# Scheduling of the deferred row-maximum transposes in the attention head preparation generator

A Trainium2 kernel in Tile, reviewed for correctness before it was run.

## The reference

~~~python
import math
import jax, jax.numpy as jnp
from jax import lax
import numpy as np
D_MODEL = 1024
BATCH = 1
SEQ = 1024
DEPTH = 2
GRID_W = 64
CTX_LEN = 256
N_EVEN = (DEPTH + 1) // 2
N_ODD = DEPTH // 2
EPS = 1e-6
ADA_CHUNKS = 6
H_A = 8
Q_LORA = 256
KV_LORA = 128
NOPE_DIM = 64
ROPE_DIM = 32
QK_DIM = NOPE_DIM + ROPE_DIM
V_DIM = 64
ROPE_BASE = 10000.0
Q_BLOCK = 128
H_R = 8
DK_R = 64
DV_R = 64
RET_CHUNK = 128
RET_W = H_R * DK_R
MLA_IN = Q_LORA + KV_LORA + ROPE_DIM
IN_WIDTH = MLA_IN + 4 * RET_W
MIX_W = H_A * V_DIM + H_R * DV_R
S5_GROUP = 16
S5_GROUPS = D_MODEL // S5_GROUP
S5_STATE = 64
S5_CHUNK = 128
DT_MIN = 1e-3
DT_MAX = 1e-1
D_FF = 4 * D_MODEL
kernel_name = 'hybrid_mla_retention_s5_dit'
def rmsnorm(x, g):
    xf = x.astype(jnp.float32)
    y = xf * lax.rsqrt(jnp.mean(xf * xf, axis=-1, keepdims=True) + EPS)
    return (y * g.astype(jnp.float32)).astype(x.dtype)
def head_norm(o):
    mu = jnp.mean(o, axis=-1, keepdims=True)
    var = jnp.mean(jnp.square(o - mu), axis=-1, keepdims=True)
    return (o - mu) * lax.rsqrt(var + EPS)
def modulate(h, shift, scale):
    return h * (1 + scale) + shift
def apply_rotary(x, ang):
    half = x.shape[-1] // 2
    cos = jnp.cos(ang)[None, :, None, :].astype(x.dtype)
    sin = jnp.sin(ang)[None, :, None, :].astype(x.dtype)
    x1, x2 = x[..., :half], x[..., half:]
    return jnp.concatenate([x1 * cos - x2 * sin, x1 * sin + x2 * cos], axis=-1)
def axial_angles(n_tok):
    rows = n_tok // GRID_W
    r = jnp.repeat(jnp.arange(rows, dtype=jnp.float32), GRID_W)
    col = jnp.tile(jnp.arange(GRID_W, dtype=jnp.float32), rows)
    nf = ROPE_DIM // 4
    f = ROPE_BASE ** (-jnp.arange(nf, dtype=jnp.float32) / nf)
    return jnp.concatenate([r[:, None] * f, col[:, None] * f], axis=-1)
def retnet_angles(n_tok):
    nf = DK_R // 2
    theta = ROPE_BASE ** (-jnp.arange(nf, dtype=jnp.float32) / nf)
    return jnp.arange(n_tok, dtype=jnp.float32)[:, None] * theta
def squared_relu_mlp(h, w1, w2):
    return jnp.square(jax.nn.relu(h @ w1)) @ w2
def mla_heads(z, q_norm_g, w_uq, kv_norm_g, w_ukv, qn_g, kn_g, ang):
    b, t = z.shape[:2]
    cq = z[..., :Q_LORA]
    ckv = z[..., Q_LORA:Q_LORA + KV_LORA]
    kr = z[..., Q_LORA + KV_LORA:]
    q = (rmsnorm(cq, q_norm_g) @ w_uq).reshape(b, t, H_A, QK_DIM)
    kv = (rmsnorm(ckv, kv_norm_g) @ w_ukv).reshape(b, t, H_A, NOPE_DIM + V_DIM)
    k = jnp.concatenate([kv[..., :NOPE_DIM], jnp.broadcast_to(kr[:, :, None, :], (b, t, H_A, ROPE_DIM))], axis=-1)
    v = kv[..., NOPE_DIM:]
    q = rmsnorm(q, qn_g)
    k = rmsnorm(k, kn_g)
    if ang is not None:
        q = jnp.concatenate([q[..., :NOPE_DIM], apply_rotary(q[..., NOPE_DIM:], ang)], axis=-1)
        k = jnp.concatenate([k[..., :NOPE_DIM], apply_rotary(k[..., NOPE_DIM:], ang)], axis=-1)
    return q, k, v
def attend(q, k, v):
    s = jnp.einsum('bqhd,bkhd->bhqk', q, k).astype(jnp.float32) * (QK_DIM ** -0.5)
    p = jax.nn.softmax(s, axis=-1).astype(v.dtype)
    return jnp.einsum('bhqk,bkhd->bqhd', p, v)
def blocked_attend(q, k, v):
    b, n_tok = q.shape[:2]
    nb = n_tok // Q_BLOCK
    qb = q.reshape(b, nb, Q_BLOCK, H_A, QK_DIM).swapaxes(0, 1)
    o = lax.map(lambda qq: attend(qq, k, v), qb)
    return o.swapaxes(0, 1).reshape(b, n_tok, H_A * V_DIM)
def ret_heads(z, ang):
    b, t = z.shape[:2]
    rq, rk, rv, rg = jnp.split(z, 4, axis=-1)
    rq = rq.reshape(b, t, H_R, DK_R).astype(jnp.float32)
    rk = rk.reshape(b, t, H_R, DK_R).astype(jnp.float32)
    rv = rv.reshape(b, t, H_R, DV_R).astype(jnp.float32)
    if ang is not None:
        rq = apply_rotary(rq, ang)
        rk = apply_rotary(rk, ang)
    return rq, rk * (DK_R ** -0.5), rv, rg
def retention_scan(q, k, v, log_gamma, s0, strict):
    b, t, h, _ = q.shape
    dv = v.shape[-1]
    n = t // RET_CHUNK
    i = jnp.arange(RET_CHUNK, dtype=jnp.float32)
    diff = i[:, None] - i[None, :]
    mask = (diff > 0) if strict else (diff >= 0)
    intra_decay = jnp.where(mask[None], jnp.exp(jnp.where(mask, diff, 0.0)[None] * log_gamma[:, None, None]), 0.0)
    q_decay = jnp.exp((i + 1)[:, None] * log_gamma[None])
    k_decay = jnp.exp((RET_CHUNK - 1 - i)[:, None] * log_gamma[None])
    chunk_decay = jnp.exp(RET_CHUNK * log_gamma)
    def blocks(a):
        return a.reshape(b, n, RET_CHUNK, h, a.shape[-1]).swapaxes(0, 1)
    def step(s, qkv):
        qc, kc, vc = qkv
        scores = jnp.einsum('bihd,bjhd->bhij', qc, kc) * intra_decay
        o = jnp.einsum('bhij,bjhe->bihe', scores, vc) + jnp.einsum('bihd,bhde->bihe', qc, s) * q_decay[None, :, :, None]
        s = s * chunk_decay[None, :, None, None] + jnp.einsum('bjhd,bjhe->bhde', kc * k_decay[None, :, :, None], vc)
        return s, o
    s_final, o = lax.scan(step, s0, (blocks(q), blocks(k), blocks(v)))
    return o.swapaxes(0, 1).reshape(b, t, h, dv), s_final
def ret_out(o, g):
    b, t = o.shape[:2]
    return head_norm(o).reshape(b, t, H_R * DV_R).astype(g.dtype) * jax.nn.silu(g)
def mla_retention_mixer(h_c, h_l, w_in, q_norm_g, w_uq, kv_norm_g, w_ukv, qn_g, kn_g, lg_f_raw, lg_b_raw, w_out, need_ctx):
    b, n_lat = h_l.shape[:2]
    z_c = h_c @ w_in
    z_l = h_l @ w_in
    q_c, k_c, v_c = mla_heads(z_c[..., :MLA_IN], q_norm_g, w_uq, kv_norm_g, w_ukv, qn_g, kn_g, None)
    q_l, k_l, v_l = mla_heads(z_l[..., :MLA_IN], q_norm_g, w_uq, kv_norm_g, w_ukv, qn_g, kn_g, axial_angles(n_lat))
    k_all = jnp.concatenate([k_c, k_l], axis=1)
    v_all = jnp.concatenate([v_c, v_l], axis=1)
    a_l = blocked_attend(q_l, k_all, v_all)
    lg_f = jnp.log1p(-jnp.exp2(lg_f_raw.astype(jnp.float32)))
    lg_b = jnp.log1p(-jnp.exp2(lg_b_raw.astype(jnp.float32)))
    rq_c, rk_c, rv_c, rg_c = ret_heads(z_c[..., MLA_IN:], None)
    rq_l, rk_l, rv_l, rg_l = ret_heads(z_l[..., MLA_IN:], retnet_angles(n_lat))
    zero = jnp.zeros((b, H_R, DK_R, DV_R), jnp.float32)
    o_cf, s_cf = retention_scan(rq_c, rk_c, rv_c, lg_f, zero, False)
    o_cb, s_cb = retention_scan(rq_c[:, ::-1], rk_c[:, ::-1], rv_c[:, ::-1], lg_b, zero, True)
    o_lf, _ = retention_scan(rq_l, rk_l, rv_l, lg_f, s_cf, False)
    o_lb, _ = retention_scan(rq_l[:, ::-1], rk_l[:, ::-1], rv_l[:, ::-1], lg_b, s_cb, True)
    r_l = ret_out(o_lf + o_lb[:, ::-1], rg_l)
    y_l = jnp.concatenate([a_l, r_l.astype(a_l.dtype)], axis=-1) @ w_out
    if need_ctx:
        a_c = attend(q_c, k_c, v_c).reshape(b, h_c.shape[1], H_A * V_DIM)
        r_c = ret_out(o_cf + o_cb[:, ::-1], rg_c)
        y_c = jnp.concatenate([a_c, r_c.astype(a_c.dtype)], axis=-1) @ w_out
    else:
        y_c = None
    return y_c, y_l
def s5_discretize(a_re, a_im, b_re, b_im, c_re, c_im, log_dt):
    f = lambda t: t.astype(jnp.float32)
    a = lax.complex(f(a_re), f(a_im))
    dt = jnp.exp(f(log_dt))[:, None]
    a_bar = jnp.exp(dt * a)
    b_bar = ((a_bar - 1) / a)[..., None] * lax.complex(f(b_re), f(b_im))
    c_mat = lax.complex(f(c_re), f(c_im))
    return a_bar, b_bar, c_mat
def _affine_compose(e1, e2):
    a1, b1 = e1
    a2, b2 = e2
    return a1 * a2, a2 * b1 + b2
def s5_scan(u, a_bar, b_bar, c_mat, x0):
    b, t = u.shape[:2]
    n = t // S5_CHUNK
    ub = u.reshape(b, n, S5_CHUNK, S5_GROUPS, S5_GROUP).swapaxes(0, 1)
    def step(x, u_blk):
        bu = jnp.einsum('btgh,gph->btgp', u_blk.astype(jnp.complex64), b_bar)
        bu = bu.at[:, 0].add(a_bar * x)
        a = jnp.broadcast_to(a_bar, bu.shape)
        _, xs = lax.associative_scan(_affine_compose, (a, bu), axis=1)
        y = jnp.einsum('btgp,ghp->btgh', xs, c_mat).real
        return xs[:, -1], y
    x_final, ys = lax.scan(step, x0, ub)
    return ys.swapaxes(0, 1).reshape(b, t, S5_GROUPS, S5_GROUP), x_final
def s5_out(y, u, d_skip, w_glu, dtype):
    b, t = u.shape[:2]
    y = (y + d_skip.astype(jnp.float32).reshape(S5_GROUPS, S5_GROUP) * u).reshape(b, t, D_MODEL)
    z = jax.nn.gelu(y).astype(dtype) @ w_glu
    za, zb = jnp.split(z, 2, axis=-1)
    return za * jax.nn.sigmoid(zb)
def s5_mixer(h_c, h_l, p_f, p_b, d_skip, w_glu, need_ctx):
    ab_f, bb_f, c_f = s5_discretize(*p_f)
    ab_b, bb_b, c_b = s5_discretize(*p_b)
    b = h_l.shape[0]
    u_c = h_c.astype(jnp.float32).reshape(b, h_c.shape[1], S5_GROUPS, S5_GROUP)
    u_l = h_l.astype(jnp.float32).reshape(b, h_l.shape[1], S5_GROUPS, S5_GROUP)
    x0 = jnp.zeros((b, S5_GROUPS, S5_STATE), jnp.complex64)
    y_cf, x_cf = s5_scan(u_c, ab_f, bb_f, c_f, x0)
    y_cb, x_cb = s5_scan(u_c[:, ::-1], ab_b, bb_b, c_b, x0)
    y_lf, _ = s5_scan(u_l, ab_f, bb_f, c_f, x_cf)
    y_lb, _ = s5_scan(u_l[:, ::-1], ab_b, bb_b, c_b, x_cb)
    out_l = s5_out(y_lf + y_lb[:, ::-1], u_l, d_skip, w_glu, h_l.dtype)
    out_c = s5_out(y_cf + y_cb[:, ::-1], u_c, d_skip, w_glu, h_c.dtype) if need_ctx else None
    return out_c, out_l
def setup_inputs(seed: int = 0) -> dict:
    key = jax.random.key(seed)
    ks = iter(jax.random.split(key, 48))
    f32 = jnp.float32
    def nrm(shape, scale=1.0):
        return jax.random.normal(next(ks), shape, f32) * scale
    def gain(shape):
        return 1.0 + nrm(shape, 0.02)
    D = D_MODEL
    G, P, Hg = S5_GROUPS, S5_STATE, S5_GROUP
    n_idx = jnp.arange(P, dtype=f32)
    decay_init = -(5.0 + jnp.arange(H_R, dtype=f32))
    inputs = {
        'x': nrm((BATCH, SEQ, D)),
        'c': nrm((BATCH, D)),
        'ctx': nrm((BATCH, CTX_LEN, D)),
        'c_ctx': nrm((D,)),
        'ada_w': nrm((DEPTH, D, ADA_CHUNKS * D), 0.5 * D ** -0.5),
        'ada_b': nrm((DEPTH, ADA_CHUNKS * D), 0.02),
        'norm1_g': gain((DEPTH, D)),
        'norm2_g': gain((DEPTH, D)),
        'mlp_w1': nrm((DEPTH, D, D_FF), D ** -0.5),
        'mlp_w2': nrm((DEPTH, D_FF, D), D_FF ** -0.5),
        'w_in': nrm((N_EVEN, D, IN_WIDTH), D ** -0.5),
        'mla_q_norm_g': gain((N_EVEN, Q_LORA)),
        'mla_w_uq': nrm((N_EVEN, Q_LORA, H_A * QK_DIM), Q_LORA ** -0.5),
        'mla_kv_norm_g': gain((N_EVEN, KV_LORA)),
        'mla_w_ukv': nrm((N_EVEN, KV_LORA, H_A * (NOPE_DIM + V_DIM)), KV_LORA ** -0.5),
        'mla_qn_g': gain((N_EVEN, QK_DIM)),
        'mla_kn_g': gain((N_EVEN, QK_DIM)),
        'ret_lg_f': decay_init + nrm((N_EVEN, H_R), 0.1),
        'ret_lg_b': decay_init + nrm((N_EVEN, H_R), 0.1),
        'w_out': nrm((N_EVEN, MIX_W, D), MIX_W ** -0.5),
    }
    for d in ('f', 'b'):
        inputs['s5_a_re_' + d] = -0.5 + nrm((N_ODD, G, P), 0.01)
        inputs['s5_a_im_' + d] = jnp.pi * n_idx + nrm((N_ODD, G, P), 0.01)
        inputs['s5_b_re_' + d] = nrm((N_ODD, G, P, Hg), (2 * Hg) ** -0.5)
        inputs['s5_b_im_' + d] = nrm((N_ODD, G, P, Hg), (2 * Hg) ** -0.5)
        inputs['s5_c_re_' + d] = nrm((N_ODD, G, Hg, P), P ** -0.5)
        inputs['s5_c_im_' + d] = nrm((N_ODD, G, Hg, P), P ** -0.5)
        inputs['s5_log_dt_' + d] = math.log(DT_MIN) + jax.random.uniform(next(ks), (N_ODD, G), f32) * (math.log(DT_MAX) - math.log(DT_MIN))
    inputs['s5_d'] = nrm((N_ODD, D))
    inputs['s5_w_glu'] = nrm((N_ODD, D, 2 * D), D ** -0.5)
    return inputs
def reference(x, c, ctx, c_ctx, ada_w, ada_b, norm1_g, norm2_g, mlp_w1, mlp_w2, w_in, mla_q_norm_g, mla_w_uq, mla_kv_norm_g, mla_w_ukv, mla_qn_g, mla_kn_g, ret_lg_f, ret_lg_b, w_out, s5_a_re_f, s5_a_im_f, s5_b_re_f, s5_b_im_f, s5_c_re_f, s5_c_im_f, s5_log_dt_f, s5_a_re_b, s5_a_im_b, s5_b_re_b, s5_b_im_b, s5_c_re_b, s5_c_im_b, s5_log_dt_b, s5_d, s5_w_glu):
    xc = ctx
    b = x.shape[0]
    for l in range(DEPTH):
        need_ctx = l < DEPTH - 1
        mod_l = (jax.nn.silu(c) @ ada_w[l] + ada_b[l]).reshape(b, ADA_CHUNKS, 1, D_MODEL)
        mod_c = (jax.nn.silu(c_ctx) @ ada_w[l] + ada_b[l]).reshape(ADA_CHUNKS, D_MODEL)
        h_l = modulate(rmsnorm(x, norm1_g[l]), mod_l[:, 0], mod_l[:, 1])
        h_c = modulate(rmsnorm(xc, norm1_g[l]), mod_c[0], mod_c[1])
        if l % 2 == 0:
            e = l // 2
            o_c, o_l = mla_retention_mixer(h_c, h_l, w_in[e], mla_q_norm_g[e], mla_w_uq[e], mla_kv_norm_g[e], mla_w_ukv[e], mla_qn_g[e], mla_kn_g[e], ret_lg_f[e], ret_lg_b[e], w_out[e], need_ctx)
        else:
            o = l // 2
            p_f = (s5_a_re_f[o], s5_a_im_f[o], s5_b_re_f[o], s5_b_im_f[o], s5_c_re_f[o], s5_c_im_f[o], s5_log_dt_f[o])
            p_b = (s5_a_re_b[o], s5_a_im_b[o], s5_b_re_b[o], s5_b_im_b[o], s5_c_re_b[o], s5_c_im_b[o], s5_log_dt_b[o])
            o_c, o_l = s5_mixer(h_c, h_l, p_f, p_b, s5_d[o], s5_w_glu[o], need_ctx)
        x = x + mod_l[:, 2] * o_l
        h_l = modulate(rmsnorm(x, norm2_g[l]), mod_l[:, 3], mod_l[:, 4])
        x = x + mod_l[:, 5] * squared_relu_mlp(h_l, mlp_w1[l], mlp_w2[l])
        if need_ctx:
            xc = xc + mod_c[2] * o_c
            h_c = modulate(rmsnorm(xc, norm2_g[l]), mod_c[3], mod_c[4])
            xc = xc + mod_c[5] * squared_relu_mlp(h_c, mlp_w1[l], mlp_w2[l])
    return x
_drawn_inputs = setup_inputs
def setup_inputs(seed=0):
    import zlib
    import numpy as np
    out = dict(_drawn_inputs(seed))
    spreads = {}
    factors = {'norm1_g': 8.0,
     'norm2_g': 4.486,
     'mla_q_norm_g': 8.0,
     'mla_w_uq': 3.048,
     'mla_kv_norm_g': 8.0,
     'mla_qn_g': 8.0,
     'mla_kn_g': 8.0,
     's5_a_re_f': 64.0,
     's5_a_im_f': 37.344,
     's5_b_re_f': 48.672,
     's5_b_im_f': 56.36,
     's5_c_re_f': 50.52,
     's5_c_im_f': 52.552,
     's5_log_dt_f': 49.232,
     's5_a_re_b': 64.0,
     's5_a_im_b': 40.36,
     's5_b_re_b': 54.992,
     's5_b_im_b': 56.168,
     's5_c_re_b': 55.08,
     's5_c_im_b': 56.488,
     's5_log_dt_b': 50.496}
    for name, (base, spread) in spreads.items():
        noise = np.random.default_rng([zlib.crc32(name.encode()), seed]).standard_normal(out[name].shape)
        drawn = base * np.exp(spread * noise) if base else spread * noise
        out[name] = __import__('jax').numpy.asarray(drawn.astype(out[name].dtype))
    for name, factor in factors.items():
        out[name] = (out[name] * factor).astype(out[name].dtype)
    return out
~~~

## The kernel before

This version passed the check below.

Parts that the change does not touch are left out, as marked.

~~~python
import math
from contextlib import ExitStack
import numpy as np
import concourse.bass as bass
import concourse.tile as tile
from concourse import mybir
F32 = mybir.dt.float32
F32R = mybir.dt.float32r
I32 = mybir.dt.int32
AF = mybir.ActivationFunctionType
ALU = mybir.AluOpType
AX = mybir.AxisListType
PSUM = bass.MemoryType.PSUM
DRAM = bass.MemoryType.DRAM
P = 128
T = 1280
NL = 1024
KT = 8
NT = 10
EPS = 1e-6
MAGIC = 12582912.0
NW = 14
RA = 0.07
RB = 0.14
BLOCKS = ((0, 512), (512, 512), (1024, 256))
class Stat:
    def __init__(self, net, x, tmp):
        self.net, self.x, self.tmp, self.b = net, x, tmp, []
    def add(self, kt):
        net, nc = self.net, self.net.nc
        sq = self.tmp.tile([P, 512], F32, tag="nt", name="sq", bufs=3) if kt else self.tmp.tile(
# ... lines 32 to 40 left out
class Net:
# ... lines 42 to 46 left out
    def pool(self, stack, name, side="left", bufs=1):
        return stack.enter_context(self.tc.tile_pool(name=name, bufs=bufs, side=side, reuse_waits="tile"))
    def bank(self, tag="b"):
        return self.psum.tile([P, 512], F32, tag=tag, name=tag, bufs={"b": 6, "z": 2}[tag])
# ... lines 51 to 65 left out
    def setup(self):
        nc, I, top = self.nc, self.I, self.top
        self.psum = top.enter_context(self.tc.tile_pool(name="psum", bufs=8, space=PSUM))
        self.dram = top.enter_context(self.tc.tile_pool(name="dram", bufs=1, space=DRAM))
        self.const = c = self.pool(top, "const")
        self.ident = c.tile([P, P], F32, name="ident")
        nc.sync.dma_start(self.ident, I["ident"])
        self.ones = c.tile([P, P], F32, name="ones")
        nc.vector.memset(self.ones, 1.0)
        self.eps = c.tile([P, 1], F32, name="eps")
        nc.vector.memset(self.eps, EPS)
        self.M = c.tile([P, 2, 6, KT, 2], F32, name="mods")
        self.bias = c.tile([P, 2, 6, KT], F32, name="adab")
        nc.scalar.dma_start(self.bias, I["adab"])
        self.ng = c.tile([P, 2, 2, KT], F32, name="normg")
        nc.scalar.dma_start(self.ng, I["normg"])
        self.GS = c.tile([P, 2, 2, KT, 2], F32, name="gs")
        self.sc = c.tile([P, KT, 2], F32, name="silc")
# ... lines 84 to 114 left out
    def ada_start(self, p, wk):
        nc, I = self.nc, self.I
        ct = p.tile([P, KT, 2], F32, name="ct")
        nc.sync.dma_start(ct, I["cT"])
        nc.scalar.activation(self.sc, ct, AF.Silu)
        self.scd = self.dram.tile([2, 1024], F32, name="scd")
# ... lines 121 to 123 left out
        for k in range(2):
            c = wk.tile([P, 512], F32R, tag="t5", name="cs").rearrange("p (k n) -> p k n", n=P)
# ... lines 126 to 131 left out
    def ada_first(self, p, wk, cs):
        nc, I = self.nc, self.I
        b = [self.bank() for _ in range(4)]
        for kt in range(KT):
            for q in range(4):
                w = self.atile(name="w")
                nc.sync.dma_start(w, I["adaw"][kt * P:(kt + 1) * P, q * 512:(q + 1) * 512])
                wh = wk.tile([P, 512], F32R, tag="t5", name="wh")
                wl = wk.tile([P, 512], F32R, tag="t5", name="wl")
# ... lines 141 to 145 left out
        for q in range(4):
            rows = wk.tile([P, 512], F32, tag="t5", name="rows")[0:4]
# ... lines 148 to 151 left out
        tc = p.tile([P, 16, 4], F32, name="tc")
# ... lines 153 to 187 left out
    def rows(self, parts, n):
# ... lines 189 to 194 left out
        c = self.const.tile([P, 4], F32, tag="rsc", name="rsc", bufs=2)[:, 0:n // P]
# ... lines 196 to 203 left out
    def norm(self, l, w, s, x, n, o, tmp, b=None):
        nc = self.nc
        as_x = (lambda t: t[:, :n]) if len(x(0).shape) == 2 else (lambda t: t.rearrange("p (t c) -> p t c", c=P))
        if b is None:
            acc = tmp.tile([P, 512], F32, tag="nrs", name="acc", bufs=1)
            nc.scalar.activation(as_x(acc), x(0), AF.Square)
            for kt in range(1, KT):
                sq = tmp.tile([P, 512], F32, tag="nt", name="sq", bufs=3)
# ... lines 212 to 219 left out
        for kt in range(KT):
            u = tmp.tile([P, 512], F32, tag="nt", name="u", bufs=3)
# ... lines 222 to 226 left out
    def norm_in(self, s, x, hl, n, wk, early):
        nc = self.nc
        t5 = lambda name: wk.tile([P, 512], F32, tag="t5", name=name)[:, :n]
# ... lines 230 to 272 left out
    def act_tiles(self, name):
# ... lines 274 to 277 left out
        def get(kt, t0, n):
            for bi, (b0, bn) in enumerate(BLOCKS):
                if b0 <= t0 and t0 + n <= b0 + bn:
                    return tuple(x[:, t0 - b0:t0 - b0 + n] for x in d[bi, kt])
        return alloc, get
    def atile(self, n=512, dt=F32, name="at"):
        return self.act.tile([P, n], dt, tag=f"a{n}", name=name, bufs=(4 if n == 512 else 2) * KT)
    def ret_tables(self, p, tmp, wk):
        nc, I = self.nc, self.I
        v = nc.vector
        raw = tmp.tile([8, 2], F32, name="rraw")
        nc.gpsimd.dma_start(raw, I["lgc"])
        nn = tmp.tile([8, 129], F32, name="rn")
        nc.gpsimd.dma_start(nn, I["iota"][0:8, 0:129])
        two = tmp.tile([8, 2], F32, name="two")
        v.memset(two, 2.0)
        y = tmp.tile([8, 2], F32, name="ry")
        nc.gpsimd.tensor_tensor(y, two, raw, ALU.pow)
        u = tmp.tile([8, 2], F32, name="ru")
        v.tensor_scalar(u, y, -1.0, 1.0, ALU.mult, ALU.add)
        e = tmp.tile([8, 2], F32, name="re")
        v.tensor_scalar(e, u, -1.0, 1.0, ALU.mult, ALU.add)
        v.tensor_tensor(e, e, y, ALU.subtract)
        r = tmp.tile([8, 2], F32, name="rr")
        v.reciprocal(r, u)
        v.tensor_tensor(e, e, r, ALU.mult)
        E = tmp.tile([8, 2, 129], F32, name="rE")
        sq = tmp.tile([8, 2], F32, name="rsq")
# ... lines 306 to 313 left out
        f = tmp.tile([8, 2, 129], F32, name="rf")
# ... lines 315 to 317 left out
        rows = tmp.tile([8, 5, P], F32, name="rrows")
# ... lines 319 to 327 left out
        self.qdec = p.tile([P, 8, 2], F32, name="qdec")
        v.tensor_copy(self.qdec, tp[:, 0:16].rearrange("p (f h) -> p h f", f=2))
        self.kdec = p.tile([P, 8, 2], F32, name="kdec")
        v.tensor_copy(self.kdec, tp[:, 16:32].rearrange("p (f h) -> p h f", f=2))
        self.cdec = p.tile([P, 8], F32, name="cdec")
        v.tensor_copy(self.cdec, tp[:, 32:40])
        F = tmp.tile([8, 256], F32, name="toepf")
        v.tensor_scalar(F[:, 0:128], E[:, 0, 127::-1], 0.125, None, ALU.mult)
        v.tensor_scalar(F[:, 128:256], E[:, 1, 1:129], 0.125, None, ALU.mult)
        fd = self.dram.tile([8, 256], F32, name="toepd")
        nc.sync.dma_start(fd, F)
        self.D = p.tile([P, 8, P], F32, name="rdecay")
        hs = []
        for k in range(2):
            H = wk.tile([P, 512], F32, tag="t5", name="hankel").rearrange("p (h n) -> p h n", n=P)
            nc.sync.dma_start(H, bass.AP(tensor=fd.tensor, offset=fd.offset + k * 1024, ap=[[1, P], [256, 4], [1, P]]))
            hs.append(H)
        self.cosR = p.tile([P, 8, 64], F32, name="cosr")
        nc.gpsimd.dma_start(self.cosR, I["cosR"])
        self.sinR = p.tile([P, 8, 64], F32, name="sinr")
# ... lines 348 to 351 left out
    def mla_setup(self, wk, p):
        nc, I = self.nc, self.I
        self.cosA = p.tile([P, 8, 32], F32, name="cosa")
        nc.gpsimd.dma_start(self.cosA, I["cosA"])
        self.sinA = p.tile([P, 8, 32], F32, name="sina")
        nc.gpsimd.dma_start(self.sinA, I["sinA"])
        self.qkg = p.tile([P, 2, 96], F32, name="qkg")
        nc.gpsimd.dma_start(self.qkg, I["qkg"])
        self.lg3 = p.tile([P, 3], F32, name="lg3")
        nc.scalar.dma_start(self.lg3, I["lorag"])
        self.uq, self.ukv = {}, {}
        def load(src, n):
            raw = wk.tile([P, 512], F32, tag="t5", name="mwraw")
            nc.sync.dma_start(raw[:, :n], src)
            return raw
        def pair(raw, n, k):
            g = self.lg3[:, k:k + 1]
            h = wk.tile([P, 512], F32R, tag="t5", name="mwh")
            l = wk.tile([P, 512], F32R, tag="t5", name="mwl")
# ... lines 371 to 381 left out
        self.qd = self.dram.tile([T, 768], F32, name="qd")
        self.kd = self.dram.tile([T, 768], F32, name="kd")
        self.vd = self.dram.tile([T, 512], F32, name="vd")
# ... lines 385 to 389 left out
    def root(self, wk, o, parts, n, refine=False):
        t = wk.tile([P, 32], F32, tag="rs", name="rs")
# ... lines 392 to 399 left out
    def rsq(self, wk, o, parts, n):
        v = self.nc.vector
        t = wk.tile([P, 32], F32, tag="rs", name="rs")
# ... lines 403 to 408 left out
    def rope_axial(self, wk, i, x, nh):
        nc = self.nc
        c = self.cosA[:, i].unsqueeze(1).to_broadcast([P, nh, 32])
        a = wk.tile([P, 256], F32, tag="t2", name="ra")[:, :nh * 32].rearrange("p (h d) -> p h d", h=nh)
        b = wk.tile([P, 256], F32, tag="t2", name="rb")[:, :nh * 32].rearrange("p (h d) -> p h d", h=nh)
# ... lines 414 to 418 left out
    def mla_tile(self, wk, i, z):
# ... lines 420 to 422 left out
        zs = wk.tile([P, 512], F32, tag="t5", name="zm")
        nc.scalar.activation(zs[:, :416], z[:, :416], AF.Copy)
        sm = wk.tile([P, 64], F32, tag="sm", name="sm", bufs=6)
        scr = wk.tile([P, 256], F32, tag="t2", name="scr")
# ... lines 427 to 436 left out
        ch = wk.tile([P, 512], F32R, tag="t5", name="ch")
        cl = wk.tile([P, 512], F32R, tag="t5", name="cl")
# ... lines 439 to 453 left out
        vs = wk.tile([P, 512], F32, tag="t5", name="vs")
        nc.scalar.activation(vs, kvb[1], AF.Copy)
        nc.sync.dma_start(self.vd[rows], vs)
        sq = wk.tile([P, 512], F32, tag="t5", name="sq")
# ... lines 458 to 460 left out
        for f in range(2):
            sq = wk.tile([P, 512], F32, tag="t5", name="sq")
# ... lines 463 to 470 left out
        for f in range(2):
            for w in range(2):
                x = wk.tile([P, 512], F32, tag="t5", name="qk")
# ... lines 474 to 492 left out
    def ret_tile(self, wk, c, i, z, SS, tiles):
        nc = self.nc
        v4 = lambda a: a.rearrange("p (h d) -> p h d", d=64)
        zs = wk.tile([P, 512], F32, tag="t5", name="zr")
# ... lines 497 to 499 left out
        if i < 8:
            a = wk.tile([P, 256], F32, tag="t2", name="rta")
            b = wk.tile([P, 256], F32, tag="t2", name="rtb")
# ... lines 503 to 509 left out
        for w, tab in ((0, self.qdec), (1, self.kdec)):
            d = wk.tile([P, 256], F32, tag="t2", name="dec")
# ... lines 512 to 519 left out
        qkT = wk.tile([P, 256], F32, tag="t2", name="qkT")
        nc.scalar.activation(qkT, tp[:, 0:256], AF.Copy)
        if (c, i // 2) not in self.qd2:
            self.qd2[c, i // 2] = wk.tile([P, 512], F32, tag="t5", name="qdT")
# ... lines 524 to 536 left out
        for e in range(2):
            for h, nx in ((0, {8: 9, 9: 0}.get(i, i + 1)), (1, {9: 8, 8: 7}.get(i, i - 1))):
                if (h == 0 and i == 7) or (h == 1 and i == 0):
                    continue
                r = slice(64 * h, 64 * h + 64)
# ... lines 542 to 544 left out
    def ret_states(self, c, SS, tiles):
# ... lines 546 to 548 left out
        while True:
            go = [(h, od) for h, od in ((0, fo), (1, bo)) if at[h] < 9 and od[at[h]] in tiles]
            if not go:
                return
# ... lines 553 to 561 left out
    def ret_out(self, wk, c, js, tiles, SS, lag):
        nc = self.nc
        v, n = nc.vector, 4 * len(js)
        sm = wk.tile([P, 64], F32, tag="sm", name="rsm")
# ... lines 566 to 580 left out
        for m, op in enumerate(ops):
            ce = wk.tile([P, 256], F32, tag="t2", name="ce")
            v.tensor_tensor(t4(ce), t4(op), s4(1, m).unsqueeze(3).to_broadcast([P, 2, 2, 64]), ALU.subtract)
            sq = wk.tile([P, 256], F32, tag="t2", name="rsq")
# ... lines 585 to 599 left out
        for j, ce in zip(js, ces):
# ... lines 601 to 603 left out
            ro = wk.tile([P, 256], F32, tag="t2", name="ro")
            nc.scalar.activation(ro, tp[:, 0:256], AF.Copy)
            nc.sync.dma_start(self.rd[c, :, 2 * j * P:(2 * j + 2) * P], ro)
    def weights(self, wp, src, n, raws=None, eng="v"):
        nc = self.nc
        if 1:
            res = []
            for kt in range(KT):
                raw = raws() if raws else wp.tile([P, 512], F32, tag="raw", name="wraw", bufs=2)
                nc.sync.dma_start(raw[:, :n], src[kt * P:(kt + 1) * P])
                h = wp.tile([P, 512], F32R, tag="wh", name="wh", bufs=9)
                l = wp.tile([P, 512], F32R, tag="wl", name="wl", bufs=9)
                self.hi("a", h[:, :n], raw[:, :n])
                self.lo(eng, l[:, :n], raw[:, :n], h[:, :n])
                res.append((h[:, :n], l[:, :n]))
        return res
    def input_product(self, hget, wp, wk, w0, norms, done, tail, side):
        nc, I = self.nc, self.I
        self.rd = self.dram.tile([4, P, T], F32, name="rd")
        weights = lambda src, n: self.weights(wp, src, n)
        def product(i, w, n):
            z = self.bank("z")
            for kt in range(KT):
                self.mm3(z[:, :n], hget(kt, i * P, P), w[kt], kt == 0, kt == KT - 1)
            return z
        self.qd2, self.reach = {}, {}
        live = []
        def step():
            first = norms[1][1]
            for g in [g for g in live if g is first] + [g for g in live[::-1] if g is not first]:
                if next(g, live) is live:
                    live.remove(g)
        def slot(z, g, more=()):
            live.extend(more)
            live.append(g)
            step()
        def outs(c, SS, tiles, j, wait, lag):
            for _ in range(wait):
                yield
            yield from self.ret_out(wk, c, [j], tiles, SS, lag)
        for i in range(NT):
            if i == NT - 1:
                wn = weights(I["winr"][0], 512)
            if i in (4, 8):
                self.drain(norms[i // 4][1])
            z = product(i, w0, 416)
            slot(z, self.mla_tile(wk, i, z), [g for at, g in norms if at == i])
            if i:
                next(norms[1][1], None)
        for c in range(4):
            w = wn
            ss = [wk.tile([P, 512], F32, tag="t5", name="SS") for _ in range(3)]
            SS = lambda i, ss=ss: ss[i // 4][:, (i % 4) * P:(i % 4 + 1) * P]
            nc.vector.memset(SS(8)[0:64], 0.0)
            nc.vector.memset(SS(9)[64:128], 0.0)
            tiles = {}
            for n, i in enumerate((8, 9, 0, 7, 1, 6, 2, 5, 3, 4)):
                if n == NT - 1 and c < 3:
                    wn = weights(I["winr"][c + 1], 512)
                if n == 6 and c == 3:
                    first = [[wk.tile([P, 512], F32, tag="t5", name="qk0")[:, 0:480].rearrange(
                        "p (i d) -> p i d", d=96) for _ in range(2)] for _ in range(2)]
                    for src, t in zip((self.qd, self.kd), first):
                        for k in range(2):
                            nc.sync.dma_start(t[k], src[640 * k:640 * k + 640, 0:96].rearrange("(i p) n -> p i n", p=P))
                z = product(i, w, 512)
                slot(z, self.ret_tile(wk, c, i, z, SS, tiles))
                if c or n > 2:
                    next(side, None)
                    if n % 4 < 3:
                        next(side, None)
                if n == 1 and c:
                    live.extend(outs(c - 1, pSS, ptiles, j, j, 1) for j in range(NT // 2))
                if n == 4 and c == 3:
                    live.append(outs(c, SS, tiles, 4, 0, 1))
            pSS, ptiles = SS, tiles
        self.drain(side)
        done()
        tail = tail([lambda i, t=t: t[i // 5][:, i % 5] for t in first])
        run = lambda n: [next(tail) for _ in range(n)]
        run(4)
        step()
        run(3)
        step()
        run(1)
        while live:
            step()
        run(1)
        last = self.ret_out(wk, 3, [2, 1, 3, 0], tiles, SS, 1)
        next(last)
        run(4)
        self.drain(last)
        return tail
    def att_load(self, p, h):
        nc = self.nc
        t = []
        for nm, src in (("qt", self.qd), ("kt", self.kd)):
            x = p.tile([P, NT, 96], F32, tag=nm, name=nm)
            nc.sync.dma_start(x, src[:, h * 96:(h + 1) * 96].rearrange("(i p) n -> p i n", p=P))
            t.append(x)
        return t
    def att_v(self, p, pr):
        nc = self.nc
        vr = p.tile([P, NT, 128], F32, tag="vr", name="vr")
        nc.sync.dma_start(vr, self.vd[:, pr * P:(pr + 1) * P].rearrange("(i p) n -> p i n", p=P))
        if pr < 2:
            vh, vl = (p.tile([P, NT, 192], F32R, name=f"v{x}{pr}") for x in "hl")
            self.vhl.append((vh, vl))
            nc.scalar.activation(vh[:, :, 64:128], self.ones[:, 0:64].unsqueeze(1).to_broadcast([P, NT, 64]), AF.Copy)
            nc.vector.tensor_scalar(vl[:, :, 64:128], self.ones[:, 0:64].unsqueeze(1).to_broadcast([P, NT, 64]),
                                    0.0, None, ALU.mult)
        vh, vl = self.vhl[pr % 2]
        for e in range(2):
            s, x = slice(128 * e, 128 * e + 64), vr[:, :, 64 * e:64 * e + 64]
            self.hi("a", vh[:, :, s], x)
            self.lo("p", vl[:, :, s], x, vh[:, :, s])
        return vh, vl
    def wide(self, p, tag, dt):
        return p.tile([P, T], dt, tag=tag, name=tag, bufs=2)
    def out_weights(self, raw, h, l, oc, eng):
        self.nc.sync.dma_start(raw, self.I["wout"][oc])
        yield
        self.hi("a", h, raw)
        self.lo(eng, l, raw, h)
    def att_prep(self, p, h, res, src=None):
        nc = self.nc
        qt, kt = src or [lambda i, t=t: t[:, i] for t in self.att_load(p, h)]
        if h < 2:
            kh = p.tile([98, T], F32R, name=f"kh{h}")
            self.khs.append(kh)
            nc.scalar.activation(kh[96:98], self.ones[96:98, 0:1].to_broadcast([2, T]), AF.Copy)
        kh = self.khs[h % 2]
        yield
        T4 = {}
        for nm, src in (("q", qt), ("k", kt)):
            h = kh if nm == "k" else self.wide(p, "qh", F32R)[0:98]
            l = self.wide(p, nm + "l", F32R)[0:96]
            for i0 in (0, 4, 8):
                n = min(4, NT - i0)
                tp = self.bank()
                for i in range(n):
                    nc.tensor.transpose(tp[0:96, i * P:(i + 1) * P], src(i0 + i), self.ident)
                s = slice(i0 * P, (i0 + n) * P)
                nc.scalar.activation(h[0:96, s], tp[0:96, :n * P], AF.Copy)
                nc.vector.tensor_tensor(l[:, s], tp[0:96, :n * P], h[0:96, s].bitcast(F32), ALU.subtract)
                yield
            T4[nm] = (h, l)
        (qh, ql), (kh, kl) = T4["q"], T4["k"]
        res.append((qh, ql, kh, kl))
        mx = self.apm.tile([P, NT, 3], F32, tag="mx", name="mx", bufs=2)
        nc.gpsimd.memset(mx, -3.0e38)
        m = self.apm.tile([P, NT], F32, tag="m", name="m", bufs=2)
        mh = self.apm.tile([P, NT], F32R, tag="mh", name="mh", bufs=2)
        mt = self.apm.tile([P, NT, 32], F32, tag="mt", name="mt", bufs=2)
        nc.gpsimd.memset(mt, 0.0)
        pend = []
        for i in range(NT):
            q = (qh[0:96, i * P:(i + 1) * P], ql[:, i * P:(i + 1) * P])
            for n, (t0, tn) in enumerate(BLOCKS):
                if i >= 8 and n < 2:
                    continue
                b = self.bank()
                self.mm3(b[:, :tn], q, (kh[0:96, t0:t0 + tn], kl[:, t0:t0 + tn]), True, True)
                nc.vector.tensor_reduce(mx[:, i, n:n + 1], b[:, :tn], AX.X, ALU.max)
            if i % 4 == 1 and pend:
                pend.pop()()
            yield
            if i not in (3, 7, 9):
                continue
            s = slice(i // 4 * 4, i + 1)
            nc.vector.tensor_reduce(m[:, s], mx[:, s], AX.X, ALU.max)
            nc.vector.tensor_scalar(m[:, s], m[:, s], -1.0, None, ALU.mult)
            nc.vector.tensor_copy(mh[:, s], m[:, s])
            nc.vector.tensor_copy(mt[:, s, 0], mh[:, s].bitcast(F32))
            nc.vector.tensor_tensor(mt[:, s, 1], m[:, s], mh[:, s].bitcast(F32), ALU.subtract)
            def rows(s=s):
                n = s.stop - s.start
                tp = self.bank()
                nc.tensor.transpose(tp[0:32 * n, 0:P], mt[:, s].rearrange("p i c -> p (i c)"), self.ident)
                for k in range(n):
                    nc.scalar.activation(qh[96:98, (s.start + k) * P:(s.start + k + 1) * P],
                                         tp[32 * k:32 * k + 2, 0:P], AF.Copy)
            pend.append(rows)
        pend.pop()()
        yield
    def att_main(self, p, pr, e, T4, V, get, late):
        nc = self.nc
        qh, ql, kh, kl = T4
        vh, vl = V
        vc = slice(64 * e, 64 * e + 128)
        os_, ss = slice(64 * e, 64 * e + 64), slice(64 - 64 * e, 128 - 64 * e)
        mm = nc.tensor.matmul
        def values(pv, j, ph, pl, tn, first, last):
            self.mm3(pv[:, :tn], (vh[:, j, vc], vl[:, j, vc]), (ph[:, :tn], pl[:, :tn]), first, last)
        def finish(pv, t0, tn):
            rc = p.tile([P, 512], F32, tag="rc", name="rc", bufs=1)
            nc.vector.reciprocal(rc[os_, :tn], pv[ss, :tn])
            av = p.tile([P, 512], F32, tag="av", name="av", bufs=1)
            nc.vector.tensor_tensor(av[os_, :tn], pv[os_, :tn], rc[os_, :tn], ALU.mult)
            h, l = get(pr, t0, tn)
            nc.scalar.activation(h[os_], av[os_, :tn], AF.Copy)
            nc.gpsimd.tensor_tensor(l[os_], av[os_, :tn], h[os_].bitcast(F32), ALU.subtract)
        for t0, tn in BLOCKS:
            keys = range(NT) if t0 < NL else (8, 9)
            pv = None
            q = slice(t0, t0 + tn)
            for j in keys:
                k = slice(j * P, (j + 1) * P)
                st = self.bank("z")
                mm(st[:, :tn], kh[:, k], qh[:, q], start=True, stop=False)
                mm(st[:, :tn], kh[0:96, k], ql[:, q], start=False, stop=False)
                mm(st[:, :tn], kl[:, k], qh[0:96, q], start=False, stop=True)
                pe = p.tile([P, 512], F32, tag="pe", name="pe", bufs=3)
                nc.scalar.activation(pe[:, :tn], st[:, :tn], AF.Exp, scale=96.0 ** -0.5)
                ph = p.tile([P, 512], F32R, tag="ph", name="ph", bufs=5)
                self.hi("a", ph[:, :tn], pe[:, :tn])
                pl = p.tile([P, 512], F32R, tag="pl", name="pl", bufs=5)
                self.lo("v" if j % 3 == 1 else "p", pl[:, :tn], pe[:, :tn], ph[:, :tn])
                if j == keys[0]:
                    pv = self.bank()
                late.append((values, (pv, j, ph, pl, tn, j == keys[0], j == keys[-1])))
                if j == keys[-1]:
                    late.append((finish, (pv, t0, tn)))
                yield
                while len(late) > 4:
                    f, a = late.pop(0)
                    f(*a)
    def attention(self, pq, p, wo, get, res, first, side):
        V, late = None, []
        for h in range(8):
            pr, e = divmod(h, 2)
            if e == 0:
                V = self.att_v(p, pr)
            nx = self.att_prep(pq, h + 1, res) if h < 7 else iter(())
            for n, _ in enumerate(self.att_main(p, pr, e, res[h], V, get, late)):
                next(first, None)
                if n == 8:
                    self.drain(first)
                next(nx, None)
                next(side, None)
                if h == 7 and n in (2, NW):
                    if n == 2:
                        raw = self.wide(pq, "kl", F32)[:, 0:1024].rearrange("p (k n) -> p k n", n=P)
                        w0 = [wo.tile([P, KT, P], F32R, name=f"wo{x}0") for x in "hl"]
                        g = self.out_weights(raw, *w0, 0, "v")
                    next(g, None)
            self.drain(nx)
        for f, a in late:
            f(*a)
        self.drain(side)
        return w0
    def ret_load(self, p, get):
        nc = self.nc
        for c in range(4):
            for t0, tn in BLOCKS:
                r = p.tile([P, 512], F32, tag="av", name="rl", bufs=1)
                nc.sync.dma_start(r[:, :tn], self.rd[c, :, t0:t0 + tn])
                h, l = get(4 + c, t0, tn)
                self.hi("a", h, r[:, :tn])
                self.lo("v", l, r[:, :tn], h)
                yield
    def output_product(self, wo, get, x, after, w0):
        nc = self.nc
        ws = [w0]
        for oc in range(1, KT):
            raw = wo.tile([P, KT, P], F32, tag="raw", name="woraw", bufs=2)
            h = wo.tile([P, KT, P], F32R, tag="h", name="woh", bufs=KT - 1)
            l = wo.tile([P, KT, P], F32R, tag="l", name="wol", bufs=KT - 1)
            self.drain(self.out_weights(raw, h, l, oc, "v"))
            ws.append((h, l))
        live = []
        order = [(bi, oc) for bi in (0, 2, 1) for oc in range(KT)]
        order.remove((1, 0))
        order.insert(1, (1, 0))
        for bi, oc in order:
            t0, tn = BLOCKS[bi]
            s = 1 if t0 >= NL else 0
            b = self.bank()
            for kt in range(KT):
                self.mm3(b[:, :tn], (ws[oc][0][:, kt], ws[oc][1][:, kt]), get(kt, t0, tn), kt == 0, kt == KT - 1)
            xs = x[:, oc, t0:t0 + tn]
            nc.vector.scalar_tensor_tensor(xs, b[:, :tn], self.M[:, 0, 2, oc, s:s + 1], xs,
                                           op0=ALU.mult, op1=ALU.add)
            if live and next(live[0], live) is live:
                live.pop(0)
            if oc == KT - 1:
                live.append(after(bi))
        return live
    def split(self, p, src, tag):
        w = p.tile([P, 1024], F32, tag="raw", name="mraw", bufs=3)
        self.nc.sync.dma_start(w, src)
        t = []
        for c in (w[:, 0:512], w[:, 512:1024]):
            h, lo = (p.tile([P, 512], F32R, tag=tag + x, name=tag + x, bufs={"u": 3, "d": 4}[tag]) for x in "hl")
            self.hi("a", h, c)
            self.lo("v", lo, c, h)
            t.append((h, lo))
        return lambda k: tuple(x[:, (k % 4) * P:(k % 4 + 1) * P] for x in t[k // 4])
    def mlp(self, l, p, chunks, hget, x, beat=lambda w: None, done=None, last=iter(()), after=None, pre=iter(()), kept=()):
        nc, I = self.nc, self.I
        keep, room = {}, 0
        if kept:
            for t0, n, s in chunks:
                for oc in range(KT):
                    if (t0, oc) in kept:
                        if not room:
                            bank, room = self.bank("zzb"[len(keep) * n // 512]), 512
                        keep[t0, oc] = bank[:, 512 - room:512 - room + n], room == 512, room == n
                        room -= n
        pair = lambda src, tag: self.split(p, src, tag)
        nx = [pair(I["w1"][l, 0], "u")]
        def first(G):
            A = {}
            ws = {}
            order = [(fi, c) for fi in range(2) for c in chunks]
            if G == 0:
                order = [(fi, c) for c in chunks for fi in range(2)]
            for fi, (t0, n, s) in order:
                f = 2 * G + fi
                if fi not in ws:
                    ws[fi] = nx.pop()
                    if f < 31:
                        nx.append(pair(I["w1"][l, f + 1], "u"))
                w1 = ws[fi]
                if G == 0 and t0 != chunks[0][0]:
                    self.drain(pre)
                b = self.bank()
                for kt in range(KT):
                    self.mm3(b[:, :n], w1(kt), hget(kt, t0, n), kt == 0, kt == KT - 1)
                    beat(3 * n / 512)
                    if kt % 2:
                        next(pre, None)
                r = p.tile([P, 512], F32, tag="r", name="r", bufs=2)
                nc.scalar.activation(r[:, :n], b[:, :n], AF.Relu)
                nb = 4 if n == 512 else 2
                ah = p.tile([P, n], F32R, tag=f"ah{n}", name="ah", bufs=nb)
                nc.scalar.activation(ah, r[:, :n], AF.Square)
                nc.scalar.activation(r[:, :n], r[:, :n], AF.Square)
                al = p.tile([P, n], F32R, tag=f"al{n}", name="al", bufs=nb)
# ... lines 943 to 945 left out
        def add(oc, t0, n, s, b, end):
# ... lines 947 to 949 left out
            if end and done:
                res = p.tile([P, 512], F32, tag="r", name="res", bufs=2)
                o = as_x(res)
            nc.vector.scalar_tensor_tensor(o, as_x(b), self.M[:, l, 5, oc, s:s + 1], xs, op0=ALU.mult, op1=ALU.add)
            if end and done:
                done(oc, t0, res)
        def second(G, A, w2):
            open_ = []
            for t0, n, s in chunks:
                for oc in range(KT):
                    b, opens, closes = keep.get((t0, oc)) or (self.bank()[:, :n], True, True)
                    held, end = (t0, oc) in keep, G == 15
                    for fi in range(2):
                        self.mm3(b, w2[fi](oc), A[fi, t0], fi == 0 and opens and not (held and G),
                                 fi == 1 and closes and (end or not held))
                    if end or not held:
                        open_.append((oc, t0, n, s, b, end))
                        if closes:
                            while open_:
                                add(*open_.pop(0))
                    if end and after and oc:
                        after(oc - 1)
                    if G >= 14 and next(last, self) is not self:
                        continue
                    beat(6 * n / 512)
        A = {}
        for G in range(17):
            if G < 16:
                A[G] = first(G)
            if G:
                second(G - 1, A.pop(G - 1), w2)
            if G < 16:
                w2 = [pair(I["w2"][l, (2 * G + fi) * P:(2 * G + fi + 1) * P], "d") for fi in range(2)]
# ... lines 983 to 1000 left out
    def s5_setup(self, gp):
        d = self.dram
        self.pbd = d.tile([2, 8, 2, 64, 64], F32, name="pbd")
        self.bst = d.tile([P, 32, 2, 2, P], F32, name="bst")
        self.cst = d.tile([P, 32, 2, 2, P], F32, name="cst")
        self.tst = d.tile([64, 32, 240], F32, name="tst")
        self.csd = d.tile([P, 64, 2, 160], F32, name="csd")
        self.R8 = self.const.tile([P, 64], F32, name="R8")
        self.pw = [gp.tile([P, 9, 64], F32, name=f"pw{k}") for k in range(2)]
        self.fr = [gp.tile([P, 64], F32, name=f"fr{k}") for k in range(2)]
        self.io = gp.tile([P, 160], F32, name="io")
        self.hpi = gp.tile([P, 1], F32, name="hpi")
        self.eye = gp.tile([P, 16], F32, name="eye16")
        self.dr = gp.tile([P, 16], F32, name="dr")
        self.bb = []
        self.bx = gp.tile([P, 2, 2, 32], F32, name="bx")
        self.nc.vector.memset(self.bx, 0.0)
    def s5_base(self):
# ... lines 1019 to 1021 left out
        def new():
            if not free:
                t = self.atile(name="gc")
                free.extend(t[:, k * 64:(k + 1) * 64] for k in range(8))
            return free.pop()
        def load(nm):
            t = new()
# ... lines 1029 to 1268 left out
    def s5_lags(self, it, o1):
        nc, v = self.nc, self.nc.vector
        b = self.bank()
        for d in (1, 0):
            for r in range(2):
                for k in range(4):
                    R = slice(64 * (k % 2), 64 * (k % 2) + 64)
# ... lines 1276 to 1279 left out
        E = self.atile(name="E")[:, 0:240]
# ... lines 1281 to 1302 left out
    def s5_main(self, p, last):
# ... lines 1304 to 1311 left out
        def load(q):
            B, C = (self.atile(name=nm).rearrange("p (d w k) -> p d w k", d=2, w=2) for nm in "BC")
            nc.sync.dma_start(B, self.bst[:, q])
            CS = p.tile([P, 2, 4, 160], F32, tag="CS", name="CS", bufs=3)
# ... lines 1316 to 1323 left out
        def spread(q):
            CS = sl[q][3]
            nc.scalar.activation(CS[:, :, 0], CS[:, :, 3], AF.Copy, scale=-1.0)
            nc.scalar.activation(CS[:, :, 1], CS[:, :, 2], AF.Copy)
            dec = p.tile([P, 2, 2, 160], F32, tag="dec", name="dec", bufs=2)
# ... lines 1329 to 1331 left out
        def states(q):
            B, C, Tt, CS = sl[q]
            dec = decs.pop(q)
            t = p.tile([P, 2, 2, 320], F32, tag="st", name="st", bufs=1)
            for d in range(2):
# ... lines 1337 to 1348 left out
            sm = p.tile([P, 2, 320], F32, tag="sm", name="sm", bufs=1)
            v.tensor_tensor(sm, t[:, :, 0], t[:, :, 1], ALU.add)
            z = p.tile([P, 2, 2, 160], F32, tag="sz", name="sz", bufs=2)
# ... lines 1352 to 1361 left out
        def outs(q):
# ... lines 1363 to 1368 left out
            for d in range(2):
                for r, w in ((0, 0), (1, 0), (0, 1), (1, 1)):
                    for k, h in ((0, 0), (1, 1), (0, 1), (1, 0)):
                        R = slice(64 * k, 64 * k + 64)
                        H = slice(64 * h, 64 * h + 64)
                        mm(o[k][H], A[q, d][R, r, w, H], C[R, d, w], start=False, stop=d == 1 and r == 1 and w == 1)
            if q % 4 == 3:
                for th in range(2):
# ... lines 1377 to 1382 left out
        ut = p.tile([P, 64, 192], F32, name="ut")
        mask = p.tile([P, 2, 160], F32, name="mask")
# ... lines 1385 to 1391 left out
        for q in range(32):
            states(q)
            if q < 31:
                spread(q + 1)
            if q % 4 == 0 and q < 28:
                inputs(2 * q + 8, 8)
            if q < 29:
# ... lines 1399 to 1403 left out
    def glu(self, p, x, after, side):
        nc, I = self.nc, self.I
        for th in range(2):
# ... lines 1407 to 1415 left out
            for oc in range(KT):
                b = []
                for w in (oc + KT, oc):
                    wt = self.split(p, I["glu"][w], "u")
                    z = self.bank()
                    for kt in range(KT):
                        self.mm3(z, wt(kt), yT[kt], kt == 0, kt == KT - 1)
                        if kt % 4 == 3 and (th or oc):
                            next(side, None)
                    b.append(z)
                sgm = p.tile([P, 512], F32, tag="r", name="sgm", bufs=2)
# ... lines 1427 to 1436 left out
    def run(self, stop=None):
# ... lines 1438 to 1444 left out
        def hget(kt, t0, n):
            for bi, (b0, bn) in enumerate(BLOCKS):
                if b0 <= t0 and t0 + n <= b0 + bn:
                    return tuple(a[:, t0 - b0:t0 - b0 + n] for a in hl[bi][kt])
        def xload(eng, bi):
# ... lines 1450 to 1456 left out
        class WK:
            @staticmethod
            def tile(shape, dt, tag, name, bufs=None):
                return wk.tile(shape, dt, tag=tag, name=name, bufs=nb[tag])
# ... lines 1461 to 1464 left out
        with ExitStack() as s2:
# ... lines 1466 to 1470 left out
            w0 = self.weights(wp, I["win0"], 416, lambda: WK.tile([P, 512], F32, tag="t5", name="wraw"), "p")
# ... lines 1472 to 1474 left out
            rows = self.ada_row(lambda name: wp.tile([P, 512], F32, name=name))
# ... lines 1476 to 1489 left out
        mods = self.ada_rest(lambda: WK.tile([P, 512], F32, "t5", "aw"), rows, [(0, j) for j in range(2, 6)])
# ... lines 1491 to 1508 left out
        self.x = x = xp.tile([P, KT, T], F32, name="x")
# ... lines 1510 to 1528 left out
        self.ud = self.dram.tile([1024, 8, 192], F32, name="ud")
# ... lines 1530 to 1563 left out
        with ExitStack() as st:
# ... lines 1565 to 1574 left out
            def after(th, oc):
                sums[th].add(oc)
                if th == 0 and oc == KT - 1:
                    g0.append(nrm2(0))
                if th and oc:
                    next(g0[0], None)
            a256 = lambda name="aw": self.atile(256, F32, name)
# ... lines 1582 to 1595 left out
def tables():
# ... lines 1597 to 1601 left out
    col = np.tile(np.arange(64, dtype=f4), 16)
# ... lines 1603 to 1607 left out
    return dict(
# ... lines 1609 to 1611 left out
        iota=np.tile(np.arange(256, dtype=f4), (128, 1)),
    )
def prepare(i):
# ... lines 1615 to 1637 left out
    S = lambda nm: np.stack([g[f"s5_{nm}_{d}"][0] for d in dirs])
# ... lines 1639 to 1648 left out
    o["eye16"] = np.tile(np.eye(16, dtype=np.float32), (8, 1))
    o["glu"] = g["s5_w_glu"][0].reshape(8, 128, 16, 128).transpose(2, 1, 0, 3).reshape(16, 128, 1024)
    return {k: np.ascontiguousarray(v) for k, v in o.items()}
def kernel(**inputs):
# ... lines 1653 to 1656 left out
    I = {k[3:]: nc.dram_tensor(k, v.shape, mybir.dt.from_np(v.dtype), kind="ExternalInput").ap()
         for k, v in arrays.items()}
    out = nc.dram_tensor("out_x", (P, KT, NL), F32, kind="ExternalOutput").ap()
# ... lines 1660 to 1667 left out
~~~

## The change

`att_prep` prepares one head's split queries and keys, computes per-query score maxima, and puts the negated maxima into rows 96 and 97 of `qh`, so that the score matmul subtracts them. The change runs the first group's transpose and row copies at query tile 6 instead of tile 5. The other two groups run after the loop, each behind its own `yield`. This gives the vector work on the maxima more time before TensorE needs its result, and spreads the transposes over more steps of the attention loop that drives the generator.

~~~diff
--- before.py
+++ after.py
@@ -764,9 +764,9 @@
                     continue
                 b = self.bank()
                 self.mm3(b[:, :tn], q, (kh[0:96, t0:t0 + tn], kl[:, t0:t0 + tn]), True, True)
                 nc.vector.tensor_reduce(mx[:, i, n:n + 1], b[:, :tn], AX.X, ALU.max)
-            if i % 4 == 1 and pend:
+            if i == 6:
                 pend.pop()()
             yield
             if i not in (3, 7, 9):
                 continue
@@ -783,9 +783,11 @@
                 for k in range(n):
                     nc.scalar.activation(qh[96:98, (s.start + k) * P:(s.start + k + 1) * P],
                                          tp[32 * k:32 * k + 2, 0:P], AF.Copy)
             pend.append(rows)
-        pend.pop()()
+        for f in pend:
+            yield
+            f()
         yield
     def att_main(self, p, pr, e, T4, V, get, late):
         nc = self.nc
         qh, ql, kh, kl = T4
~~~

## The check

The check is the build for the chip, then a run in the instruction-level simulator with its race detector on. The run must end, and the outputs must be finite and agree with the reference within bounds. The ways it can end:

A. it passes
B. a data race: two accesses to the same memory (SBUF, PSUM or DRAM) that nothing orders, a PSUM bank conflict among them
C. a semaphore race: a wait that different increments can meet, or an increment or clear that is not ordered with a wait and can change what the wait sees
D. deadlock or hang: instructions wait on each other for ever, whether the build finds the cycle, the simulator stops, or the run times out
E. NaN or inf turns up in an output or on the way
F. wrong values: finite, but they differ from the reference by more than the check allows
G. a read of memory that was never written or still holds another tile's data, or an access out of bounds
H. the build refuses the kernel: no space, an operand or instruction that the hardware rules do not allow, or a check of the builder such as low-precision accumulation
I. the chip stops the program with an error

## The review, before the run

**Queue of closures.** Groups are appended after the yields of `i` = 3, 7 and 9. The new `if i == 6` always finds exactly the first group in `pend`, so the pop is legal. After the loop `pend` holds the groups for tiles 4..7 and 8..9, and `for f in pend` runs both. Every group runs once. `s=s` is bound per closure, and `n` inside `rows` is local.

**Step count.** Before, the yields were 1 + 6 + 10 + 1 = 18. Now they are 1 + 6 + 10 + 2 + 1 = 20.

**Heads 1 to 7.** `att_main` yields 10 + 10 + 2 = 22 times, so `next(nx, None)` is called 22 times and `self.drain(nx)` follows. Tiles 4..7 get their rows at n = 18 and tiles 8..9 at n = 19. All of this precedes the next head's first score matmul. The two `qh` slots and the alternating `khs` keep preparation and use apart. Safe.

**Head 0.** This generator is driven by hand at the end of `input_product`: `run(4)`, `run(3)`, `run(1)`, `run(1)`, `run(4)`, 13 steps in all.
- Step 1 ends at the yield after `kh`.
- Steps 2 to 7 are the six transpose groups.
- Steps 8 to 13 are `i` = 0..5.

In the old code `i` = 5 met `i % 4 == 1` with the first group pending. Step 13 therefore wrote `qh[96:98, 0:512]` just before `return tail`. In the new code that write belongs to `i` = 6, which is step 14.

The shown code makes step 14 inside `attention`, at `next(first, None)`. That line is in the body of `for n, _ in enumerate(self.att_main(...))`, so `att_main` has already run to its first yield. Before that yield it issues `mm(st[:, :tn], kh[:, k], qh[:, q], start=True, stop=False)` with j = 0 and q = 0:512. `qh` here is the 98-partition view, so the matmul reads partitions 96 and 97 of columns 0..511.

Only `h[0:96, s]` has been written there. Tile orders accesses in the order the code makes them, so the later ACT copy becomes a write after this read. No wait can make the matmul see it.

**What the read finds.** `qh` is first allocated by the tail, after `done()`. Its bytes probably lie where an earlier phase's tile lived, so the simulator would refuse the read. If they were never written, the simulator would refuse the read as well. Stale finite values would give a wrong softmax weight for key tile 0 of head 0.

**Rest of head 0.** Key tiles 1..9 of the first block follow step 14 and are sound. Tiles 4..7 get their rows at n = 5 and tiles 8..9 at n = 6. That is before `drain(first)` at n = 8 and before the second block at n = 10.

**PSUM.** `rows` takes one "b" bank, as before. The 32·n output partitions are at most 128, and ACT reads start at multiples of 32. The order of bank requests changes, but each bank is released by its own ACT copies, and `pv` holds only one or two. No cycle found. Tile's tracking still orders the writes and reads of each bank.

**SBUF small tiles.** `mt`, `mh`, `m` and `mx` have two slots and one generator's lifetime. Closures read only slices already filled: `mt[:, s]` is written before `pend.append(rows)`, and the padding comes from the memset. Safe.

**Semaphores, numerics.** No manual semaphores. The arithmetic of the maxima is unchanged.

**Least trust:** the fixed 13-step prelude for head 0 against the pop moved to `i` = 6. The only escape would be an additional `next` on this generator in the omitted part of `run`. The old count of 13 reaches exactly the old pop, which speaks against one.

Chances: A 12%, B 2%, C 1%, D 3%, E 16%, F 5%, G 59%, H 1%, I 1%.
Forecast: G.

## The result

The version read memory that it had not written, or went out of bounds.

~~~text
RuntimeError: Attempt to read data for sbuf tensor qh_5557 (id: 1063) accessed memory that's potentially conflicting with
  - wh_4523 (line 614, 
~~~

## The repair

A later version passed the same check. Against the failing version:

~~~diff
--- before.py
+++ after.py
@@ -722,18 +722,19 @@
         return p.tile([P, T], dt, tag=tag, name=tag, bufs=2)
     def out_weights(self, raw, h, l, oc, eng):
         self.nc.sync.dma_start(raw, self.I["wout"][oc])
         yield
         self.hi("a", h, raw)
         self.lo(eng, l, raw, h)
     def att_prep(self, p, h, res, src=None):
         nc = self.nc
         qt, kt = src or [lambda i, t=t: t[:, i] for t in self.att_load(p, h)]
+        at_once = h == 0
         if h < 2:
             kh = p.tile([98, T], F32R, name=f"kh{h}")
             self.khs.append(kh)
             nc.scalar.activation(kh[96:98], self.ones[96:98, 0:1].to_broadcast([2, T]), AF.Copy)
         kh = self.khs[h % 2]
         yield
         T4 = {}
         for nm, src in (("q", qt), ("k", kt)):
             h = kh if nm == "k" else self.wide(p, "qh", F32R)[0:98]
@@ -759,19 +760,19 @@
         pend = []
         for i in range(NT):
             q = (qh[0:96, i * P:(i + 1) * P], ql[:, i * P:(i + 1) * P])
             for n, (t0, tn) in enumerate(BLOCKS):
                 if i >= 8 and n < 2:
                     continue
                 b = self.bank()
                 self.mm3(b[:, :tn], q, (kh[0:96, t0:t0 + tn], kl[:, t0:t0 + tn]), True, True)
                 nc.vector.tensor_reduce(mx[:, i, n:n + 1], b[:, :tn], AX.X, ALU.max)
-            if i == 6:
+            if pend and (i % 4 == 1 if at_once else i == 6):
                 pend.pop()()
             yield
             if i not in (3, 7, 9):
                 continue
             s = slice(i // 4 * 4, i + 1)
             nc.vector.tensor_reduce(m[:, s], mx[:, s], AX.X, ALU.max)
             nc.vector.tensor_scalar(m[:, s], m[:, s], -1.0, None, ALU.mult)
             nc.vector.tensor_copy(mh[:, s], m[:, s])
             nc.vector.tensor_copy(mt[:, s, 0], mh[:, s].bitcast(F32))
@@ -779,19 +780,20 @@
             def rows(s=s):
                 n = s.stop - s.start
                 tp = self.bank()
                 nc.tensor.transpose(tp[0:32 * n, 0:P], mt[:, s].rearrange("p i c -> p (i c)"), self.ident)
                 for k in range(n):
                     nc.scalar.activation(qh[96:98, (s.start + k) * P:(s.start + k + 1) * P],
                                          tp[32 * k:32 * k + 2, 0:P], AF.Copy)
             pend.append(rows)
         for f in pend:
-            yield
+            if not at_once:
+                yield
             f()
         yield
     def att_main(self, p, pr, e, T4, V, get, late):
         nc = self.nc
         qh, ql, kh, kl = T4
         vh, vl = V
         vc = slice(64 * e, 64 * e + 128)
         os_, ss = slice(64 * e, 64 * e + 64), slice(64 - 64 * e, 128 - 64 * e)
         mm = nc.tensor.matmul
~~~

## Which parts matter

Each of these was run through the same check:

- only the part of the repair at lines 731 to 731 (from `if h < 2:`) of the failing version: read memory that it had not written, or went out of bounds, as before
- the repair without its part at lines 768 to 768 (from `if i == 6:`) of the failing version: read memory that it had not written, or went out of bounds, as before
- the repair without its part at lines 788 to 788 (from `yield`) of the failing version: passed the check

## Why

**Lines at fault.** The change moved the first group's pop from `if i % 4 == 1 and pend:` to `if i == 6:`. `pend` then holds the closure for query tiles 0..3. It writes the negated maxima into `qh[96:98, ...]`, columns 0..511. The only reader of those two rows in the printed code is `mm(st[:, :tn], kh[:, k], qh[:, q], start=True, stop=False)` in `att_main`. The score-maximum products in `att_prep` read `qh[0:96, ...]` only.

**Arithmetic.** Head 0's generator is stepped by hand at the end of `input_product`: `run(4)`, `run(3)`, `run(1)`, `run(1)`, `run(4)`, 13 steps in all.
- Step 1 ends at the yield after `kh`.
- Steps 2 to 7 are the six transpose groups.
- Steps 8 to 13 are `i` = 0..5.

The old pop at `i` = 5 ran in step 13. The new one runs in step 14, which is the first `next(first, None)` in `attention`. That call is in the body of the loop over `att_main`, so `att_main` has already reached its first yield. By then it has issued the score matmul for key tile 0 with `q` = 0:512. In code order, that matmul reads rows 96 and 97 before the copies that fill them.

**The message.** It names a read of `qh_5557` against bytes of `wh_4523 (line 614, `. Counting on from the marker "601 to 603 left out", line 614 is `h = wp.tile([P, 512], F32R, tag="wh", name="wh", bufs=9)` in `weights`. That tile spans 128 partitions, so it covers 96 and 97. The `qh` tile took that space, rows 96 and 97 of these columns were not yet rewritten, and the simulator refused the read.

**What the repair does.** Its working line is `if pend and (i % 4 == 1 if at_once else i == 6):`. For head 0 it pops at `i` = 5, step 13, again before attention starts. The `pend` guard is needed because `i` = 1 also satisfies `i % 4 == 1` while the list is empty. Head 0's second group is then popped at `i` = 9. Heads 1 to 7 keep `i == 6`; they are prepared entirely during the previous head and closed by `self.drain(nx)`.

`at_once = h == 0` must stand before the `for nm, src` loop, because that loop rebinds `h` to a tile handle. Alone it changes nothing, and the run with only that part failed as before.

The repair without the line 768 part failed as before. The repair without the line 788 part passed. So the definition together with the line 768 condition is enough. This is a cure, not a silenced check: the write now comes before the read in code order.

The conditional `yield` at 788 has nothing to do with this fault. With it left unconditional, head 0's rows for tiles 8..9 come at step 19, which is n = 5. The block that reads columns 1024 and up begins at n = 20.

**Not settled.** The message is cut off and prints neither the reading instruction nor its columns. Which call of `weights` owned `wh_4523` is not shown. Stepping the tail 14 times by hand, with the change otherwise kept, should also put the write first; not run.

## On a chip

It would do harm on a chip: by the code, the first score matmul of head 0 would multiply the ones in `kh[96:98]` with leftover bytes in rows 96 and 97 of `qh`. Key tile 0 of queries 0..511 would then get an arbitrary offset where the other key tiles get the negated maximum, so the softmax would mix inconsistent weights. This rests on the code alone; the size of the error was not run.

## The review in hindsight

The review was right in cause and letter. The deciding step was to count the hand-driven steps, "13 steps in all", against the generator's own yields and to find that the pop had moved to step 14. It then noticed that `next(first, None)` sits in the body of the loop over `att_main`, so the first score matmul is already issued.

It also gave the reason no wait could help: a write that comes later in code order is ordered after the read.

Its guess that the bytes "probably lie where an earlier phase's tile lived" is confirmed by `wh_4523` in the message. Its clearing of heads 1 to 7 agrees with the passing repair, which keeps `i == 6` for those heads. Its clearing of the rest of head 0 rests on the code: both passing runs write the rows of tiles 4..7 at step 17, not at the step 19 of the failing version, so that timing was not run to the end.

## What to carry to other kernels

When work moves across a `yield` in a generator, find every caller that steps it a fixed number of times and recount which step now holds each write. Check the first consumer against that count, and remember that a loop body runs only after the loop's own generator has run up to the yield of that pass, with whatever it issues before it. A scheduler that takes order from the code makes a late write follow the read, so added waiting cannot repair it. A generator used both through a drain and through a hand-counted prelude needs both uses checked.
